# A change to a kernel

A Trainium2 kernel in Tile. Each change is traced through the code before it is run; then its result is given, and at the end why.

## The reference

~~~python
import jax, jax.numpy as jnp
from jax import lax
import numpy as np
D_MODEL = 1024
BATCH = 1
SEQ = 1024
DEPTH = 2
N_CONV_LAYERS = DEPTH // 2
N_MLA_LAYERS = DEPTH - N_CONV_LAYERS
CONV_WIDTH = 3
V_HEAD_DIM = 128
N_HEADS = D_MODEL // V_HEAD_DIM
QK_NOPE_DIM = 128
QK_ROPE_DIM = 64
KV_LORA_RANK = D_MODEL // 4
Q_LORA_RANK = 3 * D_MODEL // 8
D_FF = -(-8 * D_MODEL // (3 * 256)) * 256
ROPE_THETA = 10000.0
RMS_EPS = 1e-6
Q_BLOCK = 128
kernel_name = "yoco_shortconv_mla_hybrid"
def rms_norm(x, g):
    xf = x.astype(jnp.float32)
    y = xf * lax.rsqrt(jnp.mean(xf * xf, axis=-1, keepdims=True) + RMS_EPS)
    return (y * g.astype(jnp.float32)).astype(x.dtype)
def rope_tables(positions):
    inv_freq = ROPE_THETA ** (-jnp.arange(0, QK_ROPE_DIM, 2, dtype=jnp.float32) / QK_ROPE_DIM)
    ang = positions.astype(jnp.float32)[..., None] * inv_freq
    return jnp.cos(ang), jnp.sin(ang)
def apply_rope(x, cos, sin):
    cos = cos.astype(x.dtype)
    sin = sin.astype(x.dtype)
    x1, x2 = jnp.split(x, 2, axis=-1)
    return jnp.concatenate([x1 * cos - x2 * sin, x1 * sin + x2 * cos], axis=-1)
def short_conv_mixer(h, w_in, conv_w, w_out):
    s = h.shape[1]
    u = h @ w_in
    gate_b, gate_c, val = jnp.split(u, 3, axis=-1)
    z = gate_c * val
    zp = jnp.pad(z, ((0, 0), (CONV_WIDTH - 1, 0), (0, 0)))
    conv = sum(conv_w[k] * zp[:, k:k + s] for k in range(CONV_WIDTH))
    return (gate_b * conv) @ w_out
def swiglu_ffn(h, w13, w2):
    g, u = jnp.split(h @ w13, 2, axis=-1)
    return (jax.nn.silu(g) * u) @ w2
def shared_mla_kv(h, kv_norm_g, w_dkv, kv_latent_norm_g, w_ukv, cos, sin):
    b, s, _ = h.shape
    hn = rms_norm(h, kv_norm_g)
    ckv = hn @ w_dkv
    c_lat = rms_norm(ckv[..., :KV_LORA_RANK], kv_latent_norm_g)
    k_pe = apply_rope(ckv[..., KV_LORA_RANK:], cos, sin)
    kv = (c_lat @ w_ukv).reshape(b, s, N_HEADS, QK_NOPE_DIM + V_HEAD_DIM)
    k_nope, v = kv[..., :QK_NOPE_DIM], kv[..., QK_NOPE_DIM:]
    return k_nope, k_pe, v
def causal_block_attention(q_nope, q_pe, k_nope, k_pe, v):
    b, s = q_nope.shape[:2]
    nb = s // Q_BLOCK
    qn = q_nope.reshape(b, nb, Q_BLOCK, N_HEADS, QK_NOPE_DIM).transpose(1, 0, 2, 3, 4)
    qr = q_pe.reshape(b, nb, Q_BLOCK, N_HEADS, QK_ROPE_DIM).transpose(1, 0, 2, 3, 4)
    starts = jnp.arange(nb, dtype=jnp.int32) * Q_BLOCK
    k_idx = jnp.arange(s, dtype=jnp.int32)
    scale = (QK_NOPE_DIM + QK_ROPE_DIM) ** -0.5
    neg = jnp.finfo(jnp.float32).min
    def one_block(args):
        qn_b, qr_b, start = args
        sc = (jnp.einsum('bqhd,bkhd->bhqk', qn_b, k_nope)
              + jnp.einsum('bqhr,bkr->bhqk', qr_b, k_pe))
        sc = sc.astype(jnp.float32) * scale
        q_idx = start + jnp.arange(Q_BLOCK, dtype=jnp.int32)
        mask = k_idx[None, :] <= q_idx[:, None]
        p = jax.nn.softmax(jnp.where(mask, sc, neg), axis=-1).astype(v.dtype)
        return jnp.einsum('bhqk,bkhd->bqhd', p, v)
    out = lax.map(one_block, (qn, qr, starts))
    return out.transpose(1, 0, 2, 3, 4).reshape(b, s, N_HEADS, V_HEAD_DIM)
def mla_mixer(h, w_dq, q_norm_g, w_uq, w_o, k_nope, k_pe, v, cos_h, sin_h):
    b, s, _ = h.shape
    cq = rms_norm(h @ w_dq, q_norm_g)
    q = (cq @ w_uq).reshape(b, s, N_HEADS, QK_NOPE_DIM + QK_ROPE_DIM)
    q_nope = q[..., :QK_NOPE_DIM]
    q_pe = apply_rope(q[..., QK_NOPE_DIM:], cos_h, sin_h)
    attn = causal_block_attention(q_nope, q_pe, k_nope, k_pe, v)
    return attn.reshape(b, s, N_HEADS * V_HEAD_DIM) @ w_o
def setup_inputs(seed: int = 0) -> dict:
    key = jax.random.key(seed)
    ks = iter(jax.random.split(key, 32))
    f32 = jnp.float32
    res_scale = (2 * DEPTH) ** -0.5
    def w(shape, fan_in, extra=1.0):
        return jax.random.normal(next(ks), shape, f32) * (fan_in ** -0.5) * extra
    def gain(shape):
        return 1.0 + 0.02 * jax.random.normal(next(ks), shape, f32)
    na, nm = N_CONV_LAYERS, N_MLA_LAYERS
    x = jax.random.normal(next(ks), (BATCH, SEQ, D_MODEL), f32)
    positions = jnp.broadcast_to(jnp.arange(SEQ, dtype=jnp.int32), (BATCH, SEQ))
    return {
        "x": x,
        "positions": positions,
        "conv_norm_g": gain((na, D_MODEL)),
        "conv_w_in": w((na, D_MODEL, 3 * D_MODEL), D_MODEL),
        "conv_w": w((na, CONV_WIDTH, D_MODEL), CONV_WIDTH),
        "conv_w_out": w((na, D_MODEL, D_MODEL), D_MODEL, res_scale),
        "conv_ffn_norm_g": gain((na, D_MODEL)),
        "conv_ffn_w13": w((na, D_MODEL, 2 * D_FF), D_MODEL),
        "conv_ffn_w2": w((na, D_FF, D_MODEL), D_FF, res_scale),
        "kv_norm_g": gain((D_MODEL,)),
        "w_dkv": w((D_MODEL, KV_LORA_RANK + QK_ROPE_DIM), D_MODEL),
        "kv_latent_norm_g": gain((KV_LORA_RANK,)),
        "w_ukv": w((KV_LORA_RANK, N_HEADS * (QK_NOPE_DIM + V_HEAD_DIM)), KV_LORA_RANK),
        "mla_norm_g": gain((nm, D_MODEL)),
        "mla_w_dq": w((nm, D_MODEL, Q_LORA_RANK), D_MODEL),
        "mla_q_norm_g": gain((nm, Q_LORA_RANK)),
        "mla_w_uq": w((nm, Q_LORA_RANK, N_HEADS * (QK_NOPE_DIM + QK_ROPE_DIM)), Q_LORA_RANK),
        "mla_w_o": w((nm, N_HEADS * V_HEAD_DIM, D_MODEL), N_HEADS * V_HEAD_DIM, res_scale),
        "mla_ffn_norm_g": gain((nm, D_MODEL)),
        "mla_ffn_w13": w((nm, D_MODEL, 2 * D_FF), D_MODEL),
        "mla_ffn_w2": w((nm, D_FF, D_MODEL), D_FF, res_scale),
        "final_norm_g": gain((D_MODEL,)),
    }
def reference(x, positions,
              conv_norm_g, conv_w_in, conv_w, conv_w_out,
              conv_ffn_norm_g, conv_ffn_w13, conv_ffn_w2,
              kv_norm_g, w_dkv, kv_latent_norm_g, w_ukv,
              mla_norm_g, mla_w_dq, mla_q_norm_g, mla_w_uq, mla_w_o,
              mla_ffn_norm_g, mla_ffn_w13, mla_ffn_w2,
              final_norm_g):
    cos, sin = rope_tables(positions)
    cos_h, sin_h = cos[:, :, None, :], sin[:, :, None, :]
    h = x
    k_nope = k_pe = v = None
    for i in range(DEPTH):
        if i < N_CONV_LAYERS:
            h = h + short_conv_mixer(rms_norm(h, conv_norm_g[i]), conv_w_in[i], conv_w[i], conv_w_out[i])
            h = h + swiglu_ffn(rms_norm(h, conv_ffn_norm_g[i]), conv_ffn_w13[i], conv_ffn_w2[i])
        else:
            if i == N_CONV_LAYERS:
                k_nope, k_pe, v = shared_mla_kv(h, kv_norm_g, w_dkv, kv_latent_norm_g, w_ukv, cos, sin)
            j = i - N_CONV_LAYERS
            h = h + mla_mixer(rms_norm(h, mla_norm_g[j]), mla_w_dq[j], mla_q_norm_g[j], mla_w_uq[j],
                              mla_w_o[j], k_nope, k_pe, v, cos_h, sin_h)
            h = h + swiglu_ffn(rms_norm(h, mla_ffn_norm_g[j]), mla_ffn_w13[j], mla_ffn_w2[j])
    return rms_norm(h, final_norm_g)
_drawn_inputs = setup_inputs
def setup_inputs(seed=0):
    import zlib
    import numpy as np
    out = dict(_drawn_inputs(seed))
    spreads = {}
    factors = {'conv_norm_g': 3.21,
     'conv_ffn_norm_g': 6.997,
     'kv_norm_g': 8.0,
     'kv_latent_norm_g': 8.0,
     'mla_norm_g': 8.0,
     'mla_q_norm_g': 8.0,
     'mla_ffn_norm_g': 23.564,
     'final_norm_g': 8.724}
    for name, (base, spread) in spreads.items():
        noise = np.random.default_rng([zlib.crc32(name.encode()), seed]).standard_normal(out[name].shape)
        drawn = base * np.exp(spread * noise) if base else spread * noise
        out[name] = __import__('jax').numpy.asarray(drawn.astype(out[name].dtype))
    for name, factor in factors.items():
        out[name] = (out[name] * factor).astype(out[name].dtype)
    return out
~~~

## The kernel

This version passes the check below. Parts that the changes do not touch are left out, as marked.

~~~python
from contextlib import ExitStack
import numpy as np
import concourse.bass as bass
import concourse.tile as tile
from concourse import mybir
from concourse._compat import with_exitstack
F32 = mybir.dt.float32
F32R = mybir.dt.float32r
I32 = mybir.dt.int32
AF = mybir.ActivationFunctionType
ALU = mybir.AluOpType
AX = mybir.AxisListType
P = 128
S = 1024
D = 1024
KD = D // P
DFF = 2816
KF = DFF // P
# ... lines 19 to 41 left out
def trunk(ctx, tc, aps, out):
    nc = tc.nc
    A = aps
# ... lines 45 to 59 left out
    dram = ctx.enter_context(tc.tile_pool(name="dram", bufs=1, space=bass.MemoryType.DRAM))
# ... lines 61 to 72 left out
    def work(name, shape=None, dt=F32):
        return pslot(name, "t", 7, dt, shape or [P, S])
# ... lines 75 to 82 left out
    def split(hi, lo, src, gain=None, eng=None):
        if gain is None:
            nc.scalar.copy(out=hi, in_=src)
            (eng or nc.vector).tensor_tensor(lo, src, hi.bitcast(F32), ALU.subtract)
        else:
            nc.scalar.activation(hi, src, AF.Copy, scale=gain)
            nc.vector.scalar_tensor_tensor(lo, src, gain, hi.bitcast(F32), ALU.mult, ALU.subtract)
# ... lines 90 to 106 left out
    def gemm(ps, wh, wl, xh, xl, kc, first=True, last=True):
        ps = halves_of(ps)
        hs = [slice(0, 512), slice(512, S)]
        for i, k in enumerate(kc):
            st, en = first and i == 0, last and i == len(kc) - 1
# ... lines 112 to 125 left out
    enter("conv")
# ... lines 127 to 146 left out
    def square_acc(acc, src, first, new=tmp):
        if first:
# ... lines 149 to 153 left out
    def rsqrt(sums, nt, dim):
        var = small.tile([P, KD], F32, name="var")[:, :nt]
        nc.vector.tensor_scalar(var, sums, 1.0 / dim, EPS, ALU.mult, ALU.add)
        r = small.tile([P, KD], F32, name="r")[:, :nt]
        nc.scalar.activation(r, var, AF.Sqrt)
        nc.vector.reciprocal(r, r)
        e = small.tile([P, KD], F32, name="e")[:, :nt]
        nc.vector.tensor_tensor(e, r, r, ALU.mult)
        nc.vector.tensor_tensor(e, e, var, ALU.mult)
        nc.vector.tensor_scalar(e, e, -0.5, 1.5, ALU.mult, ALU.add)
        rs = small.tile([P, KD], F32, name="rs", bufs=3)[:, :nt]
        nc.vector.tensor_tensor(rs, r, e, ALU.mult)
        return rs
    def token_sums(blocks):
        sp = ps1("sp")
        for tb, parts in enumerate(blocks):
            for i, a in enumerate(parts):
# ... lines 171 to 174 left out
    def diagonals(dg, rs, nt):
        nc.vector.tensor_tensor(dg[:, :nt * P].rearrange("p (a b) -> p a b", b=P),
                                ident.unsqueeze(1).broadcast_to([P, nt, P]),
                                rs.unsqueeze(2).broadcast_to([P, nt, P]), ALU.mult)
# ... lines 179 to 189 left out
    class Stream:
        def __init__(self):
            self.h = [None] * KD
            self.acc = None
    st = Stream()
    hd = dram.tile([KD, P, S], F32, name="hd")
    md = {"conv": dram.tile([KD, P, S], F32, name="md_conv")}
    for nm in ("f1", "f2"):
        md[nm] = dram.tile([7, KF // 2, P, 512], F32, name="md_" + nm)
        md[nm + "w"] = dram.tile([7, (KF // 2 + 1) // 2, P, S], F32, name="mw_" + nm)
    class Steps:
        def __init__(self):
            self.pe, self.pre, self.post = [], {}, {}
        def add(self, fn):
            self.pe.append(fn)
            return len(self.pe) - 1
        def before(self, n, *fns):
            self.pre.setdefault(max(n, 0), []).extend(fns)
        def after(self, n, *fns):
            self.post.setdefault(n, []).extend(fns)
        def run(self):
            end = max([len(self.pe)] + [n + 1 for n in (*self.pre, *self.post)])
            with tc.manual_schedule():
                for n in range(end):
                    for fn in self.pre.get(n, ()):
                        fn()
                    if n < len(self.pe):
                        self.pe[n]()
                    for fn in self.post.get(n, ()):
                        fn()
    class Operand:
        def __init__(self, gname):
            self.gname, self.raw, self.X, self.late = gname, {}, {}, []
        def block(self, f, t, kk, R):
            b = slot("xraw")
            for c in range(2):
                k = f * 4 + 2 * kk + c
                nc.vector.scalar_tensor_tensor(b[:, c * 512:(c + 1) * 512], st.h[k][:, t * 512:(t + 1) * 512],
                                               gcol(self.gname, k), R, ALU.mult, ALU.mult)
            self.raw.setdefault((f, t), {})[kk] = b
            return b
        def flush(self):
            while self.late:
                self.late.pop(0)()
        def part(self, name, kk, b):
            hi, lo = slot("xh", F32R), slot("xl", F32R)
            nc.scalar.copy(out=hi, in_=b)
            self.late.append(lambda: nc.vector.tensor_tensor(lo, b, hi.bitcast(F32), ALU.subtract))
            self.X.setdefault(name, {})[kk] = (hi, lo)
        def first(self, f, kk, R):
# ... lines 240 to 242 left out
        def sub(self, o, a, b):
            nc.vector.tensor_tensor(o, a, b, ALU.subtract)
        def second(self, new):
# ... lines 246 to 262 left out
            def last(kk):
# ... lines 264 to 268 left out
            return out + [lambda f=f, kk=kk: f(kk) for f in (t3, t1, t4, last) for kk in range(2)]
    class Quad:
        def __init__(self, wv, ca, cb, first, done):
            self.wv, self.ca, self.cb, self.first, self.done = wv, ca, cb, first, done
            self.W, self.bank = {}, {}
        def load(self, c):
# ... lines 275 to 277 left out
        def load_a(self):
            self.ra = self.load(self.ca)
        def load_b(self):
            self.rb = self.load(self.cb)
        def pair(self, *names):
# ... lines 283 to 285 left out
            if len(names) == 2 and at[names[0]][0] == at[names[1]][0]:
                split(hi, lo, src[at[names[0]][0]])
            else:
                for i, n in enumerate(names):
                    c, (s, p) = slice(i * 512, (i + 1) * 512), at[n]
                    split(hi[:, c], lo[:, c], src[s][:, p * 512:(p + 1) * 512])
            for i, n in enumerate(names):
                self.W[n] = (hi, lo, 512 * i)
        S1 = None
        def sums(self):
            self.S1 = half_tile("wsum")
            gt = nc.gpsimd.tensor_tensor
            a, b = self.ra, self.rb
            gt(self.S1, b[:, :512], b[:, 512:], ALU.add)
            gt(b[:, :512], a[:, :512], b[:, :512], ALU.subtract)
            gt(a[:, :512], self.S1, a[:, :512], ALU.subtract)
            gt(a[:, 512:], a[:, 512:], a[:, :512], ALU.subtract)
        def product(self, i, X):
            h, l, o = self.W[i]
            self.bank[i] = ps1("q")
            for c in range(4):
                xh, xl = X[c // 2]
                cs = slice(c % 2 * 512, c % 2 * 512 + 512)
                ws = slice(o + c * P, o + (c + 1) * P)
                three(self.bank[i], h[:, ws], l[:, ws], xh[:, cs], xl[:, cs], c == 0, c == 3)
        def evict(self, name):
            b = self.bank.pop(name)
            add = lambda o, a: nc.vector.tensor_tensor(o, b, a, ALU.add)
            if name == 1:
                self.C1 = work("c1")
                nc.scalar.copy(out=self.C1[:, 512:], in_=b)
            elif name == 2:
                add(self.C1[:, :512], self.C1[:, 512:])
                if self.first != AF.Copy:
                    nc.scalar.activation(self.C1[:, :512], self.C1[:, :512], self.first)
            elif name == 6:
                add(self.C1[:, 512:], self.C1[:, 512:])
            elif name == 7:
                self.C2 = work("c2")
                add(self.C2[:, :512], self.C1[:, 512:])
            elif name == 5:
                add(self.C2[:, 512:], self.C2[:, :512])
                add(self.C1[:, 512:], self.C1[:, 512:])
            elif name == 4:
                add(self.C2[:, :512], self.C2[:, :512])
            else:
                add(self.C1[:, 512:], self.C1[:, 512:])
                if self.first != AF.Copy:
                    nc.scalar.activation(self.C1[:, 512:], self.C1[:, 512:], self.first)
        def add(self, steps, op, name):
            n = steps.add(lambda: self.product(
# ... lines 337 to 343 stand in the diff
        head, n0 = quads[:FILL], len(steps.pe)
        for x in head:
            n = x.add(steps, op, 1)
            steps.before(n - 9, x.load_a)
            steps.before(n - 2, lambda x=x: x.pair(1, 2))
            x.add(steps, op, 2)
        a, b = quads[:2]
        n6, n = {}, {}
        for x, i in [(a, 6), (b, 6), (a, 7), (b, 7), *((x, i) for x in (a, b) for i in (5, 4, 3))]:
            n[x, i] = x.add(steps, op, i)
        for i, x in enumerate((a, b)):
            m = n[x, 6]
            steps.before(m - 11 + i, x.load_a, x.load_b)
            steps.before(m - 4 + 2 * i, x.sums)
            steps.before(m - 2 + i, lambda x=x: x.pair(6, 7))
            steps.before(n[x, 5] - 2, lambda x=x: x.pair(5, 4))
            steps.before(n[x, 3] - 2, lambda x=x: x.pair(3))
        for x in quads[2:]:
            m = None
            if x not in head:
                m = x.add(steps, op, 1)
                steps.before(m - 10, x.load_a)
                steps.before(m - 9, x.load_b)
                steps.before(m - 3, lambda x=x: x.pair(1, 2))
                x.add(steps, op, 2)
            for i in (6, 7, 5, 4, 3):
                n[x, i] = x.add(steps, op, i)
            if m is None:
                m = n[x, 6] - 2
                steps.before(m - 9, x.load_a, x.load_b)
            steps.before(m - 3, x.sums)
            steps.before(n[x, 6] - 2, lambda x=x: x.pair(6, 3))
            steps.before(n[x, 7] - 2, lambda x=x: x.pair(7, 4))
            steps.before(n[x, 5] - 2, lambda x=x: x.pair(5))
        return n0
    def load_h(order):
        for n in order:
            st.h[n] = slot("h")
            nc.sync.dma_start(st.h[n], hd[n])
    def complete(n, t, final, keep=True):
        final(n, t)
        if t and keep:
            nc.sync.dma_start(hd[n], st.h[n])
    class Plain:
        def __init__(self, steps, wv, groups, x, final):
            self.ends = []
            for t in range(2):
                for cb in range(2):
                    self.product(steps, wv, groups, x, final, t, cb)
        def product(self, steps, wv, groups, x, final, t, cb):
            banks = []
            for g, ks in enumerate(groups):
                n, box = len(ks) * 512, {}
                def load(box=box, ks=ks, n=n):
                    box["raw"] = raw_tile("wp")[:, :n]
                    nc.sync.dma_start(box["raw"].rearrange("p (k m) -> p k m", m=512),
                                      wv[:, ks[0]:ks[-1] + 1, cb * 512:(cb + 1) * 512])
                def parts(box=box, n=n):
                    box["w"] = hi_tile("wp_hi")[:, :n], lo_tile("wp_lo")[:, :n]
                    split(*box["w"], box["raw"])
                for c in range(len(ks)):
                    def run(box=box, g=g, c=c, ks=ks):
                        if g == 0 and c == 0:
                            banks.extend(ps1("pl") for _ in range(4))
                        wh, wl = box["w"]
                        xh, xl = x.get(t, g, c)
                        for q in range(4):
                            ws = slice(c * 512 + q * P, c * 512 + (q + 1) * P)
                            three(banks[q], wh[:, ws], wl[:, ws], xh, xl, g == 0 and c == 0,
                                  g == len(groups) - 1 and c == len(ks) - 1)
                    s = steps.add(run)
                    if c == 0:
                        steps.before(s - 7, load)
                        steps.before(s - 2, parts)
                        if cb == 0:
                            x.prepare(steps, s, t, g)
            self.ends.append(s)
            def evict(q):
                n = cb * 4 + q
                hv = st.h[n][:, t * 512:(t + 1) * 512]
                nc.vector.tensor_tensor(hv, hv, banks[q], ALU.add)
                complete(n, t, final)
            for q in range(4):
                steps.after(s + (q if not (t and cb) else 0), lambda q=q: evict(q))
    class Streamed:
        def __init__(self, m, groups, start):
            self.m, self.groups, self.start, self.p = m, groups, start, {}
        def prepare(self, steps, s, t, g):
            box, ks = {}, self.groups[g]
            def load():
                box["x"] = slot("m")
                nc.sync.dma_start(box["x"].rearrange("p (k t) -> p k t", k=len(ks)),
                                  self.m[ks[0]:ks[-1] + 1, :, t * 512:(t + 1) * 512].rearrange("k p t -> p k t"))
# ... lines 437 to 443 stand in the diff
    class Kept:
        def __init__(self, O, groups):
            self.O, self.groups = O, groups
        def prepare(self, *a):
            pass
        def get(self, t, g, c):
            return [x[:, t * 512:(t + 1) * 512] for x in self.O[self.groups[g][c] - self.groups[0][0]]]
    SEVEN = (
        (((1, 0), (1, 1), 1), ((0, 0),), ((1, 0, 1), (1, 1, -1))),
        (((0, 0), (0, 1), 1), ((1, 1),), ((0, 0, -1), (0, 1, 1))),
        (((1, 1),), ((1, 0), (0, 0), -1), ((1, 0, 1), (0, 0, 1))),
        (((0, 0), (1, 1), 1), ((0, 0), (1, 1), 1), ((0, 0, 1), (1, 1, 1))),
        (((0, 1), (1, 1), -1), ((1, 0), (1, 1), 1), ((0, 0, 1),)),
        (((0, 0),), ((0, 1), (1, 1), -1), ((0, 1, 1), (1, 1, 1))),
        (((1, 0), (0, 0), -1), ((0, 0), (0, 1), 1), ((1, 1, 1),)),
    )
    LAST = {(1, 0): 2, (0, 0): 4, (0, 1): 5, (1, 1): 6}
    class Down:
        def __init__(self, steps, m, ws, nk, w, final, keep=True):
            self.m, self.ws, self.half, self.final, self.keep = m, ws, nk // 2, final, keep
            self.groups = [list(range(a, min(a + 2, self.half))) for a in range(0, self.half, 2)]
            self.wv = w.rearrange("(k p) n -> p k n", p=P)
            self.ends = []
            for i in range(7):
                self.product(steps, i)
        def product(self, steps, i):
            wb, mb, outs = SEVEN[i]
            banks = []
            for g, ks in enumerate(self.groups):
                n = len(ks) * 512
                box = {}
                def load_m(box=box, ks=ks, n=n):
                    box["m"] = slot("m")[:, :n]
                    nc.sync.dma_start(box["m"].rearrange("p (k t) -> p k t", t=512),
                                      self.m[i, ks[0]:ks[-1] + 1].rearrange("k p t -> p k t"))
                def load_w(box=box, g=g, ks=ks, n=n):
                    r = box["w"] = raw_tile("w2")[:, :n]
                    if len(wb) == 3:
                        nc.sync.dma_start(r, self.ws[i, g][:, :n])
                    else:
                        (cb, kb), = wb
                        k = kb * self.half + ks[0]
                        nc.sync.dma_start(r.rearrange("p (k m) -> p k m", m=512),
                                          self.wv[:, k:k + len(ks), cb * 512:(cb + 1) * 512])
                def parts(box=box, n=n):
                    for key in ("m", "w"):
                        hi, lo = hi_tile(key + "p_hi")[:, :n], lo_tile(key + "p_lo")[:, :n]
                        split(hi, lo, box[key])
                        box[key + "p"] = (hi, lo)
                for c, k in enumerate(ks):
# ... lines 494 to 502 left out
                    if c == 0:
# ... lines 504 to 506 left out
                        steps.before(max(s - 8, self.start + 2) if g == len(self.groups) - 1 else s - 8, load_m)
                        steps.before(s - 7, load_w)
                        steps.before(s - 2, parts)
            self.ends.append(s)
            todo = [(q, *o) for q in range(4) for o in outs]
            def evict(q, cb, t, sign):
                hv = st.h[cb * 4 + q][:, t * 512:(t + 1) * 512]
                nc.vector.tensor_tensor(hv, hv, banks[q], ALU.add if sign > 0 else ALU.subtract)
                if LAST[cb, t] == i:
                    complete(cb * 4 + q, t, self.final, self.keep)
            for j, o in enumerate(todo):
                steps.after(s + (j // 2 if i < 6 else 0), lambda o=o: evict(*o))
    class Norm:
        def __init__(self):
            self.sq = [[], []]
        def add(self, n, t):
            sq = work("nsq")[:, :512]
            nc.scalar.activation(sq, st.h[n][:, t * 512:(t + 1) * 512], AF.Square)
            a = self.sq[t]
            a.append(sq)
            if len(a) > 2 and not (t and n > 4):
                nc.vector.tensor_tensor(a[0], a[0], a.pop(1), ALU.add)
        def sums(self, t):
            return token_sums(blocks_of(*self.sq[t]))
    class Boundary:
        def __init__(self, gname):
            self.op, self.norm = Operand(gname), Norm()
        def first(self, steps, n, at):
            def R():
                self.R0 = work("R0")[:, :512]
                nc.scalar.copy(out=self.R0, in_=bcast(self.d, 1)[0])
            steps.before(n, lambda: setattr(self, "d", diag(half_tile, self.norm.sums(0), 4)))
            steps.before(n + 1, R)
            for m, (f, kk) in zip(at, ((0, 0), (0, 1), (1, 0), (1, 1))):
                steps.before(m, lambda f=f, kk=kk: self.op.first(f, kk, self.R0))
            steps.before(at[-1], self.op.flush)
        def second(self, steps, n):
            steps.before(n + 2, lambda: setattr(self, "d", diag(half_tile, self.norm.sums(1), 4)))
            steps.before(n + 4, lambda: setattr(self, "R1", bcast(self.d, 1)[0]))
            todo = self.op.second(lambda f, kk: self.op.block(f, 1, kk, self.R1))
            for m, fn in zip((4, 4, 5, 6, 7, 8, 9, 10, 11, 11, 12, 13, 14, 15), todo):
                steps.before(n + m, fn)
    x2 = A["x"].rearrange("a b c -> (a b) c")
    w_in = A["conv_w_in"].rearrange("a k n -> (a k) n").rearrange("(k p) n -> p k n", p=P)
    kept = {}
    def conv_pair(j):
        def done(c1, c2):
            nc.vector.tensor_tensor(c1, c1, c2, ALU.mult)
            cw = lambda k: gcol("conv_w", k * KD + j)
            c = slot("conv")
            nc.vector.tensor_scalar(c, c1, cw(2), None, ALU.mult)
# ... lines 558 to 571 stand in the diff
    xop = Operand("conv_norm_g")
    xs, xsum = {}, small.tile([P, KD], F32, name="xsum")
    def load_x(tb):
        xt[tb] = slot("xt")
        nc.sync.dma_start(xt[tb], x2[tb * P:(tb + 1) * P, :])
    def start():
        for tb in range(4):
            load_x(tb)
        conv_quads[0].load_a()
        for tb in range(4, KD):
            load_x(tb)
        st.h = [slot("h") for _ in range(KD)]
    def squares(hh):
        for tb in range(4 * hh, 4 * hh + 4):
            nc.scalar.activation(work("sq"), xt[tb], AF.Square, accum_out=xsum[:, tb:tb + 1])
        xs[hh] = rsqrt(xsum[:, 4 * hh:4 * hh + 4], 4, D)
    def gains():
        vps = ps1("vps")
        nc.tensor.transpose(vps[:, :r0], vrows[:r0, :], ident[:r0, :r0])
        nc.vector.tensor_copy(vec[:, :r0], vps[:, :r0])
    def scaled(hh):
        for tb in range(4):
            r, x = xs[hh][:, tb:tb + 1], xt[4 * hh + tb]
            if tb % 2:
                nc.scalar.activation(x, x, AF.Copy, scale=r)
            else:
                nc.vector.tensor_scalar(x, x, r, None, ALU.mult)
    def turn(pt, hh, tb, k):
        nc.tensor.transpose(pt[:, tb * P:(tb + 1) * P], xt[4 * hh + tb][:, k * P:(k + 1) * P], ident)
    def turned(hh):
        pts = [ps1("xps") for _ in range(KD)]
        for tb in range(4):
            for k in range(KD):
                turn(pts[k], hh, tb, k)
        return pts
    def chunk(hh, k):
        pt = ps1("xps")
        for tb in range(4):
            turn(pt, hh, tb, k)
        return pt
    def first_x():
        for k, pt in enumerate(turned(0)):
            nc.vector.tensor_copy(st.h[k][:, :512], pt)
        squares(0)
        gains()
        scaled(0)
    def first_parts():
        pts = turned(0)
        for f in range(2):
            for kk in range(2):
                b = slot("xraw")
                for c in range(2):
                    k = f * 4 + 2 * kk + c
                    o, g = b[:, c * 512:(c + 1) * 512], gcol("conv_norm_g", k)
                    if c:
                        nc.scalar.activation(o, pts[k], AF.Copy, scale=g)
                    else:
                        nc.vector.tensor_scalar(o, pts[k], g, None, ALU.mult)
                xop.raw.setdefault((f, 0), {})[kk] = b
                xop.flush()
                xop.part((f, 0), kk, b)
        xop.flush()
    def raw_x(ks):
        for k in ks:
            nc.scalar.copy(out=st.h[k][:, 512:], in_=chunk(1, k))
            nc.sync.dma_start(hd[k], st.h[k])
    def second_block(f, kk):
        b = slot("xraw")
        for c in range(2):
            k = f * 4 + 2 * kk + c
            nc.scalar.activation(b[:, c * 512:(c + 1) * 512], chunk(1, k), AF.Copy, scale=gcol("conv_norm_g", k))
        xop.raw.setdefault((f, 1), {})[kk] = b
    steps.before(0, start, first_x)
    up(steps, conv_quads, xop)
    steps.before(0, first_parts)
    steps.before(1, lambda: squares(1))
    steps.before(2, lambda: raw_x((0, 1, 2, 3)))
    steps.before(3, lambda: raw_x((4, 5, 6, 7)))
    steps.before(4, lambda: scaled(1))
    for m, fn in zip((5, 5, 5, 6, 6, 7, 9, 10, 11, 11, 12, 13, 14, 15), xop.second(second_block)):
        steps.before(m, fn)
    def ffn_quads(w13, m):
        wv = w13.rearrange("a k n -> (a k) n").rearrange("(k p) n -> p k n", p=P)
        first = {}
# ... lines 656 to 688 stand in the diff
                for cb, kb in SEVEN[i][0][:2]:
                    t = slot("ws")[:, :len(ks) * 512]
                    k = kb * half + ks[0]
                    nc.sync.dma_start(t.rearrange("p (k m) -> p k m", m=512),
                                      wv[:, k:k + len(ks), cb * 512:(cb + 1) * 512])
                    box["t"].append(t)
            def add(i=i, box=box):
                a, b = box["t"]
# ... lines 697 to 704 stand in the diff
    pairs = lambda a, b: [list(range(k, min(k + 2, b))) for k in range(a, b, 2)]
    bd = Boundary("conv_ffn_norm_g")
    n0 = len(steps.pe)
    steps.before(n0, lambda: load_h(range(KD)))
    pl = Plain(steps, kp(flat(A["conv_w_out"])), pairs(0, KD), Streamed(md["conv"], pairs(0, KD), n0), bd.norm.add)
    e = pl.ends
    bd.first(steps, e[1] + 5, (e[1] + 7, e[1] + 9, e[1] + 11, e[1] + 13))
    bd.second(steps, e[3] + 1)
    n0 = up(steps, ffn_quads(A["conv_ffn_w13"], md["f1"]), bd.op)
    weight_sums(steps, n0, flat(A["conv_ffn_w2"]), md["f1w"])
    rd = dram.tile([2, P, S], F32, name="rd")
    def tables(hh):
        ts, box = slice(hh * 512, (hh + 1) * 512), {}
        two_pi = 2.0 * np.pi
        magic = 1.5 * 2.0 ** 23
        m = _parts(two_pi * 1024.0, 4, 11)
        p = _parts(two_pi, 4, 11)
        lim = 3.1415925
        def load():
            a, b = slot("rot"), slot("rot")
            box.update(ang=a[:, :512], k1=a[:, 512:], k2=b[:, :512], x=b[:, 512:])
            if hh == 0:
                nc.sync.dma_start(invf, A["invf"])
            nc.sync.dma_start(box["x"].bitcast(I32), A["positions"][:, ts].broadcast_to([P, 512]))
        def begin():
            nc.vector.tensor_copy(box["ang"], box["x"].bitcast(I32))
            nc.vector.tensor_scalar(box["ang"], box["ang"], invf, None, ALU.mult)
        def rnd(k, f):
            nc.vector.tensor_scalar(box[k], box["ang"], f, magic, ALU.mult, ALU.add)
            nc.vector.tensor_scalar(box[k], box[k], -magic, None, ALU.add)
        def sub(k, part):
            nc.vector.scalar_tensor_tensor(box["ang"], box[k], -part, box["ang"], ALU.mult, ALU.add)
        def sin():
            a, k, x = box["ang"], box["k1"], box["x"]
            nc.vector.tensor_scalar(a, a, lim, -lim, ALU.min, ALU.max)
            nc.vector.tensor_scalar(k, a, -1.0, None, ALU.mult)
            nc.vector.tensor_tensor(k, k, a, ALU.max)
            nc.vector.tensor_scalar(k, k, -1.0, float(np.pi / 2), ALU.mult, ALU.add)
            nc.scalar.activation(x, a, AF.Sin)
            nc.scalar.activation(a, k, AF.Sin)
            nc.vector.tensor_scalar(x[64:128], x[64:128], -1.0, None, ALU.mult)
            nc.sync.dma_start(rd[0, :, ts], a)
            nc.sync.dma_start(rd[1, :, ts], x)
        out = [load, begin, lambda: rnd("k1", 1.0 / (two_pi * 1024.0))]
        subs = [("k1", m[0]), ("k1", m[1]), "k2", ("k2", p[0]), ("k2", p[1]), ("k1", m[2]), ("k2", p[2]),
                ("k1", m[3]), ("k2", p[3]), "k2", *(("k2", q) for q in p)]
        out += [(lambda: rnd("k2", 1.0 / two_pi)) if x == "k2" else (lambda x=x: sub(*x)) for x in subs]
        return out + [sin]
    invf = const.tile([P, 1], F32, name="invf")
    st.xh, st.xl = [None] * KD, [None] * KD
    rsq = {"acc": None, "late": []}
    def raw_parts(n, t=None):
# ... lines 757 to 759 left out
        if rsq["acc"] is None:
            rsq["acc"], rsq["seen"] = work("acc"), set()
# ... lines 762 to 768 left out
        sq = work("sqh")
# ... lines 770 to 777 left out
    dn = Down(steps, md["f1"], md["f1w"], KF, flat(A["conv_ffn_w2"]), parts_done)
    e = dn.ends
    for j, fn in enumerate(tables(0) + tables(1)):
        steps.before(dn.start + 6 + j, fn)
# ... lines 782 to 787 left out
    class Latent:
        def __init__(self, wsrc, gname, eng, dup=False):
            self.wsrc, self.gname, self.eng, self.dup = wsrc, gname, eng, dup
        def load(self):
            self.raw = raw_tile("wlat")
            self.m = ROPE if self.dup else P
            nc.sync.dma_start(self.raw[:, :KD * self.m].rearrange("p (k m) -> p k m", m=self.m), self.wsrc)
        def gain(self):
            g = vec[:, col[self.gname]:col[self.gname] + KD].unsqueeze(2)
            v = self.raw[:, :KD * self.m].rearrange("p (k m) -> p k m", m=self.m)
            self.eng.tensor_tensor(v, v, g.broadcast_to([P, KD, self.m]), ALU.mult)
# ... lines 799 to 808 left out
        def run(self, kk):
            if kk == 0:
                self.ps = [ps1("ps_l"), ps1("ps_l")]
            for k in (2 * kk, 2 * kk + 1):
                ws = slice(k * P, (k + 1) * P)
                for q in range(2):
                    ts = slice(q * 512, (q + 1) * 512)
                    three(self.ps[q], self.hi[:, ws], self.lo[:, ws], st.xh[k][:, ts], st.xl[k][:, ts], k == 0, k == KD - 1)
        def prepare(self, steps, s):
            steps.before(s - 9, self.load)
# ... lines 819 to 824 left out
    n0 = len(steps.pe)
# ... lines 826 to 832 left out
    for x, s_ in zip((*kvs, *qs, kr_), (0, 2, 8, 12, 16, 20)):
        x.prepare(steps, n0 + s_)
    lat = {}
    def r_sums():
        a = rsq["acc"]
        b = blocks_of(a, n=KD)
        for tb in range(4):
            b[4 + tb] += [sq[:, tb * P:(tb + 1) * P] for sq in rsq["late"]]
        lat["d"] = diag(work, token_sums(b), KD)
    def r_bcast():
        lat["R"] = work("R")
        for q, rp in enumerate(bcast(lat["d"], 2)):
            nc.scalar.copy(out=lat["R"][:, q * 512:(q + 1) * 512], in_=rp)
    def lat_evict(x):
        x.t = slot("lat")
        for q in range(2):
            c = slice(q * 512, (q + 1) * 512)
            nc.vector.tensor_tensor(x.t[:, c], x.ps[q], lat["R"][:, c], ALU.mult)
        x.sq = work("lsq")
        nc.scalar.activation(x.sq, x.t, AF.Square)
    def lat_sums(xs_, dim):
        lat["d"] = diag(work, token_sums(blocks_of(*[x.sq for x in xs_], n=KD)), KD, dim)
    def lat_bcast():
        lat["R2"] = bcast(lat["d"], 2)
    def lat_part(x, gname, i, new):
        for q, rp in enumerate(lat["R2"]):
            c = slice(q * 512, (q + 1) * 512)
            nc.vector.tensor_tensor(x.t[:, c], x.t[:, c], rp, ALU.mult)
# ... lines 861 to 865 left out
    steps.before(n0 + 3, r_sums)
    steps.before(n0 + 5, r_bcast)
    for x, s_ in zip((*kvs, *qs), (7, 7, 11, 15, 19)):
        steps.after(n0 + s_, lambda x=x: lat_evict(x))
    steps.before(n0 + 10, lambda: lat_sums(kvs, KVL))
    steps.before(n0 + 12, lat_bcast)
    for i, x in enumerate(kvs):
        steps.before(n0 + 12 + i, lambda i=i, x=x: lat_part(x, "kv_latent_norm_g", i, lp))
    steps.before(n0 + 21, lambda: lat_sums(qs, QL))
    steps.before(n0 + 23, lat_bcast)
    for i, x in enumerate(qs):
        steps.before(n0 + 23, lambda i=i, x=x: lat_part(x, "mla_q_norm_g", i, cq_tile if i == 0 else lp))
    kr_t = {}
    def kr_evict():
        kr_t["t"] = slot("krt")
        for q in range(2):
            c = slice(q * 512, (q + 1) * 512)
            nc.vector.tensor_tensor(kr_t["t"][:, c], kr_.ps[q], lat["R"][:, c], ALU.mult)
    steps.after(n0 + 23, kr_evict)
# ... lines 885 to 889 left out
    for i, nm in enumerate(("cos", "sin")):
        rot[nm] = pslot(nm, nm, 1)
        nc.sync.dma_start(rot[nm], rd[i])
    def rope(dst, src):
        cosT, sinT = rot["cos"], rot["sin"]
        t = tmp("rt")
        nc.vector.tensor_tensor(t[0:64], src[64:128], sinT[64:128], ALU.mult)
        nc.vector.tensor_tensor(t[64:128], src[0:64], sinT[0:64], ALU.mult)
        nc.vector.tensor_tensor(dst, src, cosT, ALU.mult)
# ... lines 899 to 943 left out
    def make_qr(h):
# ... lines 945 to 955 left out
        for a in range(2):
            t = slot("qrs", F32R)
            for i, y in enumerate((yh, yl)):
# ... lines 959 to 962 left out
    def scores(K, Q, qb):
# ... lines 964 to 967 left out
        for i, (q, k) in enumerate(terms):
# ... lines 969 to 974 left out
        nc.vector.tensor_scalar(mx, mx, -SCALE, None, ALU.mult)
# ... lines 976 to 979 left out
        nc.vector.tensor_scalar(p[:, :kw], p[:, :kw], rsum, None, ALU.mult)
        return p
    def pv(V, i, pa, pb, h):
# ... lines 983 to 988 left out
        for kb in range(0, nb, 2):
# ... lines 990 to 992 left out
            last = kb == nb - 2
            for j in range(2):
                ks = slice((kb + j) * P, (kb + j + 1) * P)
                if not (last and j == 1):
                    nc.tensor.transpose(tv[:, j, 0:P], pa[:, ks], ident)
                nc.tensor.transpose(tv[:, j, P:256], pb[:, ks], ident)
            if last:
# ... lines 1000 to 1029 left out
    def project_o(O, k0, ns, t=None, final=None):
        nk = len(O)
        hi, lo = wsplit("wo", w_o[:, k0:k0 + nk, ns[0] * P:(ns[-1] + 1) * P], [P, nk, len(ns) * P])
        for i, n in enumerate(ns):
# ... lines 1034 to 1050 left out
    for h in range(H):
# ... lines 1052 to 1057 left out
        else:
# ... lines 1059 to 1061 left out
            jobs = [lambda n=n: project_o(O0, 0, (n,)) for n in range(KD)]
# ... lines 1063 to 1065 left out
        for i in range(4):
            pa = scores(Kt[h], Qt[h], 2 * i)
            pb = scores(Kt[h], Qt[h], 2 * i + 1)
            if len(pend) == DEPTH:
                pv(*pend.pop(0))
# ... lines 1071 to 1077 left out
    steps = Steps()
# ... lines 1079 to 1081 left out
    bd.first(steps, e[1] + 4, (e[1] + 5, e[1] + 6, e[1] + 6, e[1] + 7))
    bd.second(steps, e[3] + 1)
    n0 = up(steps, ffn_quads(A["mla_ffn_w13"], md["f2"]), bd.op)
    weight_sums(steps, n0, flat(A["mla_ffn_w2"]), md["f2w"])
    fnorm = Norm()
    def finish(n, t):
        fnorm.add(n, t)
        hv = st.h[n][:, t * 512:(t + 1) * 512]
        if t and n >= 4:
            nc.vector.tensor_scalar(hv, hv, gcol("final_norm_g", n), None, ALU.mult)
        else:
            nc.scalar.activation(hv, hv, AF.Copy, scale=gcol("final_norm_g", n))
# ... lines 1094 to 1100 left out
    def out_store(tb, q):
        o, r = work("o")[:, :512], rows[tb // 4][:, tb % 4:tb % 4 + 1]
        pt = turns.pop((tb, q))
        if (tb + q) % 2 == 0:
            nc.scalar.activation(o, pt, AF.Copy, scale=r)
        else:
            nc.vector.tensor_scalar(o, pt, r, None, ALU.mult)
        nc.sync.dma_start(out[tb * P:(tb + 1) * P, q * 512:(q + 1) * 512], o)
    dn = Down(steps, md["f2"], md["f2w"], KF, flat(A["mla_ffn_w2"]), finish, keep=False)
# ... lines 1110 to 1114 left out
    for tb in range(4, KD):
        steps.before(e[6] - 6 + tb - 4, lambda tb=tb: out_turn(tb, 0))
    late = [lambda tb=tb: out_turn(tb, 1) for tb in range(4, KD)]
    stores = [lambda tb=tb, q=q: out_store(tb, q) for q in range(2) for tb in range(4, KD)]
    steps.after(e[6], lambda: out_rows(1), *late, *stores)
# ... lines 1120 to 1146 left out
~~~

## The check

Each version is built for the chip and then run in the instruction-level simulator with its race detector on. The run must end, and the outputs must be finite and agree with the reference within bounds. A version can fail by a data race, a semaphore race, a deadlock, NaN or inf, wrong values, a read of memory that it has not written, or a refusal by the build. The simulator fills memory that was never written with NaN and refuses most reads of bytes that still belong to an earlier tile. Tile gives a tile its slot at its first write; tiles of one tag take their slots in the order in which the code first writes them, while other ready work may be reordered; a deadlock over slots is found when the kernel is built.

## Change 1, to the kernel above

~~~diff
--- before.py
+++ after.py
@@ -337,7 +337,8 @@
                 name, op.X[{1: (0, 0), 2: (1, 0), 6: "T2", 7: "T3", 5: "T1", 4: "T4", 3: (1, 1)}[name]]))
             steps.after(n, lambda: self.evict(name))
             if name == 3:
-                steps.after(n + 1, lambda: self.done(self.C1, self.C2))
+                for j, fn in enumerate(self.done):
+                    steps.after(n + 1 + j, lambda fn=fn: fn(self.C1, self.C2))
             return n
     FILL = 5
     def up(steps, quads, op):
@@ -437,7 +438,7 @@
             def parts():
                 self.p[t, g] = slot("mh", F32R), slot("ml", F32R)
                 split(*self.p[t, g], box["x"])
-            steps.before(max(s - 8, self.start + 1) if g == len(self.groups) - 1 else s - 8, load)
+            steps.before(max(s - 8, self.start + 2) if g == len(self.groups) - 1 else s - 8, load)
             steps.before(s - 2, parts)
         def get(self, t, g, c):
             return [x[:, c * 512:(c + 1) * 512] for x in self.p[t, g]]
@@ -558,14 +559,13 @@
             for k in (1, 2):
                 nc.vector.scalar_tensor_tensor(c[:, k:], c1[:, :S - k], cw(2 - k), c[:, k:], ALU.mult, ALU.add)
             kept[j] = c
-        return Quad(w_in, (KD + j) * P, (2 * KD + j) * P, AF.Copy, done)
+        return Quad(w_in, (KD + j) * P, (2 * KD + j) * P, AF.Copy, [done])
     def gate_pair(j):
-        def done(c1, c2):
-            for i, c in ((j, c1), (j + 1, c2)):
-                y = kept[i]
-                nc.vector.tensor_tensor(y, y, c, ALU.mult)
-                nc.sync.dma_start(md["conv"][i], y)
-        return Quad(w_in, j * P, (j + 1) * P, AF.Copy, done)
+        def done(i, c):
+            y = kept[i]
+            nc.vector.tensor_tensor(y, y, c, ALU.mult)
+            nc.sync.dma_start(md["conv"][i], y)
+        return Quad(w_in, j * P, (j + 1) * P, AF.Copy, [lambda c1, c2: done(j, c1), lambda c1, c2: done(j + 1, c2)])
     conv_quads = [f(*a) for j in range(0, KD, 2) for f, a in ((conv_pair, (j,)), (conv_pair, (j + 1,)), (gate_pair, (j,)))]
     steps = Steps()
     xt = [None] * KD
@@ -656,33 +656,45 @@
         def store(i, j, t):
             nc.sync.dma_start(m[i, j], t)
         def one(j):
-            def done(c1, c2):
-                nc.vector.tensor_tensor(c1, c1, c2, ALU.mult)
-                if j < KF // 2:
-                    first[0] = c1
-                    return
-                j0, c0 = j - KF // 2, first.pop(0)
-                (b00, b01), (b10, b11) = [(c[:, :512], c[:, 512:]) for c in (c0, c1)]
-                store(0, j0, b00)
-                store(1, j0, b11)
-                s, tt = work("msum"), nc.vector.tensor_tensor
-                tt(s[:, :512], b00, b11, ALU.add)
-                store(3, j0, s[:, :512])
-                tt(s[:, 512:], b10, b11, ALU.add)
-                store(4, j0, s[:, 512:])
-                s = work("msum")
-                tt(s[:, :512], b01, b11, ALU.subtract)
-                store(5, j0, s[:, :512])
+            last, j0, box = j >= KF // 2, j % (KF // 2), {}
+            tt = nc.vector.tensor_tensor
+            def product(c1, c2):
+                tt(c1, c1, c2, ALU.mult)
+                first[j] = c1
+                store(1 if last else 0, j0, c1[:, 512:] if last else c1[:, :512])
+                if last:
+                    c0 = first.pop(j0)
+                    box["b"] = [(c[:, :512], c[:, 512:]) for c in (c0, c1)]
+            def low(c1, c2):
+                (b00, b01), (b10, b11) = box["b"]
+                s = box["s"] = work("msum")
+                tt(s[:, :512], b10, b11, ALU.add)
+                store(4, j0, s[:, :512])
+            def third(c1, c2):
+                (b00, b01), (b10, b11) = box["b"]
                 tt(b10, b10, b00, ALU.subtract)
                 store(2, j0, b10)
+            def right(c1, c2):
+                (b00, b01), (b10, b11) = box["b"]
+                s = box["s"]
+                tt(s[:, 512:], b01, b11, ALU.subtract)
+                store(5, j0, s[:, 512:])
+            def top(c1, c2):
+                (b00, b01), (b10, b11) = box["b"]
                 tt(b01, b00, b01, ALU.add)
                 store(6, j0, b01)
+            def corner(c1, c2):
+                (b00, b01), (b10, b11) = box["b"]
+                tt(b11, b00, b11, ALU.add)
+                store(3, j0, b11)
+            done = [product, low, third, right, top, corner] if last else [product]
             return Quad(wv, j * P, DFF + j * P, AF.Silu, done)
         return [one(j + f) for j in range(KF // 2) for f in (0, KF // 2)]
     def weight_sums(steps, n0, w, out):
         wv, half = w.rearrange("(k p) n -> p k n", p=P), KF // 2
         todo = [(i, g) for i in range(7) if len(SEVEN[i][0]) == 3 for g in range((half + 1) // 2)]
         for j, (i, g) in enumerate(todo):
+            n = n0 + 7 * (5 + j // 2) + j % 2 * 3
             ks, box = list(range(2 * g, min(2 * g + 2, half))), {}
             def load(i=i, ks=ks, box=box):
                 box["t"] = []
@@ -697,8 +709,7 @@
                 nc.gpsimd.tensor_tensor(a, a, b, ALU.add if SEVEN[i][0][2] > 0 else ALU.subtract)
             def store(i=i, g=g, ks=ks, box=box):
                 nc.sync.dma_start(out[i, g][:, :len(ks) * 512], box["t"][0])
-            n = n0 + 20 + 9 * j // 2
-            for d, fn in ((0, load), (2, add), (4, store)):
+            for d, fn in ((-2, load), (0, add), (1, store)):
                 steps.before(n + d, fn)
     flat = lambda w: w.rearrange("a k n -> (a k) n")
     kp = lambda w: w.rearrange("(k p) n -> p k n", p=P)
~~~

### Trace

1. The hunks in order.
- H1, `Quad.add`: `done` becomes a list; entry j runs after step n+1+j, where n is the quad's product 3. It touches the lifetime of `C1`, `C2` (`work`, tag "t", 7 slots).
- H2, `Streamed.prepare`: the floor of the last group's load moves from `start + 1` to `start + 2`; DRAM `md["conv"]`, `slot("m")`.
- H3, `conv_pair` and `gate_pair`: list form; `md["conv"][j+1]` is stored one step later.
- H4, `ffn_quads.one`: six stages over six steps; `m[0..6, j0]`, `work("msum")`, `first`, in-place writes to b10, b01, b11.
- H5, `weight_sums`: new step numbers for load, add and store; `slot("ws")`, `md["f1w"]`, `md["f2w"]`, the GpSimd queue.

2. H1, binding of `self.C1`. The lambdas read `self.C1, self.C2` late, but each Quad assigns them once (evict 1, evict 7). Every Quad gets a list: `[done]`, two lambdas, `[product]` or six stages. Nothing is rebound.

3. H4, values. Quad j0 (first) runs before quad j0+11 (last), seven steps apart from the sixth quad on. `first[j0] = c1` is set at n+1 and popped by the last quad's `product`. `first[j]` of the last quad is never popped, which only keeps a Python reference. The stages against `SEVEN`:
- m0 = b00, `c1[:, :512]` of the first quad; m1 = b11, `c1[:, 512:]` of the last.
- `low`: m4 = b10+b11. `third`: m2 = b10−b00, after `low` has read b10.
- `right`: m5 = b01−b11. `top`: m6 = b00+b01, after `right` has read b01.
- `corner`: m3 = b00+b11 into b11, after `low` and `right`. `store(1, j0, ...)` reads b11 by DMA earlier on the same tile, a write-after-read that Tile tracks. b00 is never overwritten.

All seven match the old formulas. All operands are fp32 SBUF on VectorE, starting at partition 0.

4. H4, do the "t" slots suffice? Take steady state with first quad A, last quad B, next first quad A′. A has products 1,2,6,7,5,4,3 at s..s+6, B at s+7..s+13, A′ at s+14..s+20.
- A.C1: written at s, now live to `corner` at s+19 (formerly s+14).
- A.C2: s+3 to s+7. B.C1: s+7 to s+19. B.C2: s+10 to s+14.
- msum: s+15 to s+17. A′.C1 from s+14, A′.C2 from s+17.

At s+14 the live tiles are A.C1, B.C1, B.C2, A′.C1: four. At s+17 they are A.C1, B.C1, msum, A′.C1, A′.C2: five of seven.

The head is tighter. `FILL = 5` gives five C1 tiles in steps 0 to 9, then a6=10, b6=11, a7=12, b7=13, a 14–16, b 17–19. At 13 five C1 plus a.C2 and b.C2 make seven, unchanged. a.C2 frees at 17, b.C2 at 20. New: msum at 21 to 23, q2 (steps 20–24) writes C2 at 21, and a.C1, b.C1 live to 25. At 21 this is five C1, msum and q2.C2: seven of seven, with no eighth needed. msum frees at 23, a.C1, b.C1 and q2.C2 at 25, q3.C2 comes at 26. `R0` is last read by `op.first`, before n0. The `new` allocations inside `second` are left out and are untouched by the change. The count closes exactly at seven.

5. H2 and H3, is `md["conv"][7]` stored before it is loaded? The last conv quad is `gate_pair(6)` with product 3 at step n, so n0 = n+1. `done(6)` runs after n0, `done(7)` after n0+1. `Plain` for t=0, cb=0 has groups at n0, n0+2, n0+4, n0+6. The last group [6,7] loads before max(n0−2, n0+2) = n0+2, which follows post(n0+1). Group [4,5] loads before n0−4. `gate_pair(4)` ends 21 steps before n, at n0−22, and stores at n0−21 and n0−20. H2 supplies exactly the step that H3 takes.

6. H4 against `Down`, are the last quad's stores emitted before their loads? The last quad's product 3 is step N−1, where N is the step at which `Down` starts. The stores for j0=10 fall as follows: m0 earlier, at the first quad; m1 after N; m4 N+1; m2 N+2; m5 N+3; m6 N+4; m3 N+5. `half` = 11, groups [0,1]…[8,9],[10], so 11 steps per product. The definition of `self.start` is left out. Product i reads j0=10 in its last group at s = N+11i+10, and loads before at least s−8 = N+11i+2.
- i=0 needs m0[10], stored after N−7.
- i=1 loads at N+13, i=2 at N+24, i=3 at N+35, all past N+5.

For j0=9 in product 0, group [8,9] has s = N+8 and loads before N; m0[9] was stored near N−21. Group [6,7] loads at N−2. Each load follows its store in emission order.

7. Tail slots. A.C1 and B.C1 now live into `Down` until N+5. `finish` first uses `work` at `complete`, `LAST[1,0] = 2`, about N+33, and `parts_done` not before that. `tables` uses `slot("rot")`. There is no overlap with the extension.

8. H5, timing. The i with three-entry weights are 0,1,3,4,6, times 6 groups: 30 jobs. The `up` stage has 22×7 = 154 steps, so N = n0+154.
- j=0: n = n0+35; load 33, add 35, store 36.
- j=1: n = 38; load 36, add 38, store 39.
- j=2: n = 42; load 40.
- j=29: n = 7·19+3 = 136; store 137.

The old last store was 20+130+4 = 154. `load_w` for i=0, g=0 comes at N−7 = n0+147, and i=6 far later, so every `ws[i, g]` is written first. `box` and `ks` are bound by default arguments, and n is used at once.

9. H5, `slot("ws")` pressure. At step 36 `store` of j=0 is registered before `load` of j=1. j=0's b is free after the add at 35, and its a frees when the store completes. The peak is about three tiles. In the old schedule j=0 loaded at 20 and stored at 24, and j=1 loaded at 24: the same overlap. The definition of `slot` is left out. If it is one shared tag, `conv` tile `kept[j+1]` lives one step longer, near the `load_h` at n0; its release needs only the DVE multiply on evicted C2 and a store. `load_h` is emitted on the sync queue before both stores, as it was before for both. A shortage there would equally have met the earlier form, which held both tiles across `load_h`; the added step overlaps only loads at n0+1, and the moved load at n0+2 lessens that.

10. GpSimd neighbours. `add` sits between `sums` calls and touches only its own ws tiles, on the same partitions per core. The Trainium skill, "GPSIMD Engine Reference", warns only of reads of partitions another core wrote; these elementwise ops have none. `store` follows one step later, ordered by Tile's dependency.

11. Weighing. Values match, every DRAM load follows its store, and PSUM use is unchanged. The tightest spot is the seven-of-seven "t" count at step 21, which would show as a build deadlock only with an unseen eighth tile. The riskiest new access is the load of `md["conv"][7]`, closed by `max(s - 8, self.start + 2)`. The version is expected to pass.

Verdict before the run: it passes the check (chance of passing: 76 in 100).

### Result

The version passed the check. It also gave the right result on a Trainium2 chip.

## Why change 1 passed

A near version produced NaN or inf:

~~~text
NonfiniteError: md_conv_91 has 65536 nan elements, 50%
~~~

From that version to this one:

~~~diff
--- before.py
+++ after.py
@@ -439,5 +439,5 @@
                 self.p[t, g] = slot("mh", F32R), slot("ml", F32R)
                 split(*self.p[t, g], box["x"])
-            steps.before(max(s - 8, self.start + 1) if g == len(self.groups) - 1 else s - 8, load)
+            steps.before(max(s - 8, self.start + 2) if g == len(self.groups) - 1 else s - 8, load)
             steps.before(s - 2, parts)
         def get(self, t, g, c):
~~~

The place most likely to break is the hand-over of `md["conv"]` through DRAM. The change splits `gate_pair`'s `done` into two entries, run by `steps.after(n + 1 + j, ...)`. The last conv quad, `gate_pair(6)`, has its product 3 at step n0−1, so `md["conv"][6]` is stored after step n0 and `md["conv"][7]` after n0+1.

In `Plain` the last group [6,7] first runs at s = n0+6, so `s - 8` is n0−2 and the floor decides. `Steps.run` emits `pre`, then the product, then `post`, so a load is behind a store only when its step is later. That rule comes from the code. `max(s - 8, self.start + 2)` places the load before n0+2, behind both stores.

The near version keeps `self.start + 1`: the load is emitted before n0+1, ahead of the store of row 7, and no earlier write exists for it to wait on. It reads 2×128×512 = 131072 elements; row 7's half is 65536, the "65536 nan elements, 50%" of `md_conv` in the message. The message does not name the row; row 7 follows from the step count. In the original kernel `start + 1` sufficed because the single `done` stored both rows after n0.

The trace in hindsight. The forecast was right. Step 5 decided it. Step 5's "`gate_pair(4)` ends 21 steps before n" holds on recount: three quads of seven steps follow it, and its stores fall after n0−21 and n0−20. Step 6 rested on the left-out lines of `Down.product` for one step per k (its bound `s - 8` holds whatever `self.start` is), step 4 on the left-out allocations in `second`, step 9 on the left-out `slot`, step 7 on the left-out `parts_done`. The build and run show that the "t" slots and the `slot` tiles sufficed: no deadlock over slots arose. They do not confirm the exact count of seven at step 21.

To carry over. When a change delays a store to DRAM scratch in a step-scheduled kernel, recount the step of every prefetching load of those rows and check that each load is emitted after its store, above all at stage boundaries where a floor such as `self.start + k` decides.
